# A change to a kernel

A Trainium2 kernel in raw Bass. Each change is traced through the code before it is run; then its result is given, and at the end why.

## The inputs

From the reference program:

~~~python
D_MODEL = 1024
BATCH = 1
SEQ = 256
DEPTH = 1
CTX_LEN = 256
GRID_W = 64
A_HEADS = 4
A_DK = 128
A_DV = 128
A_KW = A_HEADS * A_DK
A_VW = A_HEADS * A_DV
A_CHUNK = 64
B_GROUPS = 4
B_GW = 128
B_W = B_GROUPS * B_GW
B_CHUNK = 2 * GRID_W
D_FF = -(-8 * D_MODEL // (3 * 256)) * 256
N_MOD = 6
EPS = 1e-6
CTX_STATE_COLS = 2 * A_KW + A_VW
SPLIT_IDX = (A_KW, 2 * A_KW, 2 * A_KW + A_VW, 3 * A_KW + A_VW, 3 * A_KW + 2 * A_VW,
             3 * A_KW + 2 * A_VW + B_W, 3 * A_KW + 2 * A_VW + 2 * B_W,
             3 * A_KW + 2 * A_VW + 2 * B_W + D_MODEL)
IN_COLS = 3 * A_KW + 2 * A_VW + 2 * B_W + 2 * D_MODEL
DEPTH_2 = 2
N_MIXERS = 2
N_SB_LAYERS = (DEPTH_2 + 1) // 2
N_MLA_LAYERS = DEPTH_2 // 2
Q_BLOCK = 128
SB_HEADS = 16
SB_HEAD_DIM = D_MODEL // SB_HEADS
MLA_HEADS = 16
MLA_Q_LORA = 256
MLA_KV_LORA = 128
MLA_NOPE_DIM = 64
MLA_ROPE_DIM = 32
MLA_V_DIM = 64
ROPE_THETA = 10000.0
D_FF_2 = 2816
FFN_RESIDUAL_WEIGHT = 0.5
N_NORMS_PER_LAYER = 6
def setup_inputs(seed=0):
    out = dict(first_inputs(seed))
    for name, value in second_inputs(seed + 1).items():
        if name != "x":
            out[name + "_2"] = value
    return out
def setup_inputs(seed=0):
    import zlib
    import numpy as np
    out = dict(_drawn_inputs(seed))
    spreads = {}
    factors = {'ctx': 4.762,
     'c_ctx': 6.229,
     'b_mod': 3.159,
     'g_norm_a': 2.827,
     'ln_v_g': 5.714,
     'ln_v_b': 36.357,
     'b_s': 3.184,
     'mla_q_norm_2': 3.235}
    for name, (base, spread) in spreads.items():
        noise = np.random.default_rng([zlib.crc32(name.encode()), seed]).standard_normal(out[name].shape)
        drawn = base * np.exp(spread * noise) if base else spread * noise
        out[name] = __import__('jax').numpy.asarray(drawn.astype(out[name].dtype))
    for name, factor in factors.items():
        out[name] = (out[name] * factor).astype(out[name].dtype)
    return out
~~~

## The kernel

This version passes the check below. Parts that the changes do not touch are left out, as marked.

~~~python
from contextlib import ExitStack
import concourse.bass as bass
# ... lines 3 to 8 stand in the diff
AX = mybir.AxisListType.X
P = 128
T = 256
D = 1024
KD = D // P
FT = 22
# ... lines 15 to 18 left out
UP = 44
FFN = {0: 0, 1: 1, 3: 2, 4: 3, 6: 4}
NEG = -1e30
MW = 448
PARTS = {"fg": 1, "up": 4, "sbv": 4, "mla": 4, "mod": 1, "down": 1, "wo": 1, "sbo": 1, "mlao": 1}
C_ID, C_ONE, C_TRI, C_NEG, C_INV, C_SGN, C_SEL, C_END = 0, 128, 256, 384, 512, 513, 514, 516
# ... lines 25 to 53 left out
    def sig(self, kind, *of):
        n = self.count[kind] = self.count.get(kind, 0) + 1
        assert self.value.setdefault((kind, *of), n) == n, (kind, of)
        return (self.sems.get(kind), 1)
    def at(self, kind, *of):
        return (self.sems[kind], self.value[kind, *of]) if self.known else (None, 0)
# ... lines 60 to 63 left out
class Ring:
    def __init__(self, tiles):
        self.tiles, self.place = tiles, {}
        self.restart()
    def restart(self):
        self.i, self.free, self.held = 0, {}, set()
    def take(self, name, free):
        n = len(self.tiles)
        while self.i % n in self.held:
            self.i += 1
        z, self.i = self.i % n, self.i + 1
        before = self.free.get(z)
        self.place[name], self.free[z] = z, free
        return self.tiles[z], before
    def hold(self, name):
        self.held.add(self.place[name])
    def release(self, name):
        self.held.remove(self.place[name])
    def of(self, name):
        return self.tiles[self.place.get(name, 0)]
# ... lines 84 to 92 left out
    def wait_ge(self, sem, value):
        if sem is not None and self.met.get(sem.num, 0) < value:
            self.met[sem.num] = value
            self.eng.wait_ge(sem, value)
def build(nc, a, out):
    plan = weight_plan()
    chunk = {(kind, i): j for j, (kind, i, _) in enumerate(plan)}
    ctx = ExitStack()
    with ctx:
# ... lines 102 to 110 left out
        CST = fixed("CST", C_END)
# ... lines 112 to 114 left out
        MOD = fixed("MOD", 96, shape=[P, 48, 2])
# ... lines 116 to 118 left out
        RP = fixed("RP", 16, shape=[P, 8, 2])
# ... lines 120 to 133 left out
        TA = tmp("TA", 7, T, 2)
        SS = at_("SS", [P, 12, P], tmp_at)
        SL = tmp("SL", 0, T, 2)
        GG = tmp("GG", 2, T, 2)
        Y = tmp("Y", 4, 512, 2)
        PB = (base[0] + 31) // 32 * 32
        KB = 1024
        def ph(name, kb, shape, dt=F32):
            return at_(name, shape, PB + int(kb * KB), dt)
        BANK = Ring([ctx.enter_context(nc.psum_tensor(f"PS{i}", [P, 512], F32)) for i in range(8)])
        IDN = CST[:, C_ID:C_ID + 128]
        ONE = CST[:, C_ONE:C_ONE + 128]
        TRI = CST[:, C_TRI:C_TRI + 128]
        NEGM = CST[:, C_NEG:C_NEG + 128]
# ... lines 148 to 157 left out
        MR = Ring([at_(f"MR{i}", [P, T], tmp_at + 9216 + 1024 * i) for i in range(2)])
# ... lines 159 to 207 left out
        XN = Ring([ph(f"XN{i}", 64 + 4 * i, [P, 1024]) for i in range(2)])
        TN = Ring([ph(f"TN{i}", 72 + 2 * i, [P, 512]) for i in range(2)])
# ... lines 210 to 217 left out
        QK = Ring([ph(f"QK{i}", 40 + 2 * i, [P, 2, T]) for i in range(2)])
        AB = Ring([ph(f"AB{i}", 60 + 1.5 * i, [P, 384]) for i in range(4)])
        LNB = Ring([ph(f"LNB{i}", 66 + 1.5 * i, [P, 384]) for i in range(4)])
        SPB = Ring([ph(f"SPB{i}", 72 + 1.5 * i, [P, 384]) for i in range(4)])
        AW = Ring([ph(f"AW{i}", 78 + 1.5 * i, [P, 384]) for i in range(4)])
        NU = ph("NU", 57, [P, 2, P], F32R)
        SPH = Ring([ph(f"SPH{i}", 44 + 1.5 * i, [P, 384], F32R) for i in range(4)])
        SPL = Ring([ph(f"SPL{i}", 50 + 1.5 * i, [P, 384], F32R) for i in range(4)])
        RK = ph("RK", 58, [P, T])
        COS = ph("COS", 64, [P, T])
# ... lines 228 to 242 stand in the diff
        CL = ph("CL", 83, [P, 3, T], F32R)
        KR = ph("KR", 86, [P, T])
# ... lines 245 to 255 stand in the diff
        LB = lambda i: LBV[:, 32 + i:33 + i]
        OMLB = lambda i: LBV[:, 40 + i:41 + i]
        L = lambda i: LBV[:, 8 * i:8 * i + 8]
        def two(t):
            return t.rearrange("p (a b) -> p a b", a=2)
        def four(t):
# ... lines 262 to 269 stand in the diff
            c = S_NG2 + (layer * 6 + i) * 8 + k
            return SM[:, c:c + n]
        V = Values()
        sig, at = V.sig, V.at
# ... lines 274 to 287 left out
        def after(name):
            return at(*name) if name else (None, 0)
        def gated_of(v, j):
            n = FFN[v] * FT // 2 + j
            return n, n % 2, 16 * (n // 2 + 1)
        def gated_before(n):
            return tuple(FFN)[n // (FT // 2)], n % (FT // 2)
        def bank(name, free):
            tile, before = BANK.take(name, free)
            return tile, after(before)
# ... lines 298 to 303 left out
        def pe_program(pe, e):
# ... lines 305 to 321 left out
            def gate_step(src, k, *tiles):
# ... lines 323 to 326 left out
                for i in tiles:
# ... lines 328 to 332 left out
                    for t in range(2):
                        o_ = b[:, t * T:(t + 1) * T]
# ... lines 335 to 385 left out
            def mod_chunk(i, w, come):
# ... lines 387 to 389 left out
                for k in range(KD):
                    p0 = k % 4 * 32
# ... lines 392 to 435 left out
            def gla_scores(dr):
# ... lines 437 to 440 left out
                for h in range(4):
                    for n in range(4):
                        p0 = 64 * (n % 2)
# ... lines 444 to 455 left out
            def gla_states(dr):
# ... lines 457 to 463 left out
                for h in range(4):
                    for z, n in enumerate([0, 1, 2] if dr == 0 else [3, 2, 1]):
                        p0, t = 64 * (n % 2), n // 2
# ... lines 467 to 580 left out
            def turn(b, h, z):
                o_, empty = bank(("xt", b, h, z), ("tn", b, h, z) if b else ("tn1", h) if z else ("tn", 0, h, 1))
# ... lines 583 to 588 left out
            def wide(name, kind, i, h, free, lh, ll, first, last):
                w, wl, split = weights(kind, i)
                pe.wait_ge(*split)
                if first:
                    for n in range(2):
                        o_, empty = bank((*name, h, n), free(n))
# ... lines 595 to 601 left out
            def narrow(name, kind, i, h, free, first, last, n=512):
                w, wl, split = weights(kind, i)
                pe.wait_ge(*split)
                if first:
                    o_, empty = bank(name, free)
                    pe.wait_ge(*empty)
                o_ = BANK.of(name)
# ... lines 609 to 632 left out
            def out_step(name, kind, xh, xl, low, free):
                def step(p, h):
                    pe.wait_ge(*low(p, h))
                    m = wide((name,), kind, p, h, lambda n: free(h, n), xh[:, p, h * P:(h + 1) * P],
                             xl[:, p, h * P:(h + 1) * P], p == 0, p == KD - 1)
                    if h or p == KD - 1:
                        m.then_inc(*sig(name, p, h))
                        used[chunk[kind, p]] = (name, p, h)
                return step
# ... lines 642 to 670 left out
            def rows_spread(b):
                o_, empty = bank(("rk", b), ("rkc", b))
# ... lines 673 to 679 left out
            def sb_back(h):
                p0 = 64 * (h % 2)
# ... lines 682 to 689 left out
                e.matmul(b[p0:p0 + 64, 128:256], v(1), aw[:, 256:384], start=False, stop=True,
                         skip_group_check=True).then_inc(*sig("sbo", h))
            def sb_mid(h):
# ... lines 693 to 695 left out
                for z, ring in enumerate((SPH, SPL)):
                    sp = ring.of(("sp", h))
                    e.matmul(b[:, 0:384], NU[:, 0, :], sp[:, 0:384], start=False, stop=False, skip_group_check=True)
                    m = e.matmul(b[:, 128:256], NU[:, 1, :], sp[:, 256:384], start=False, stop=(z == 1),
                                 skip_group_check=True)
                m.then_inc(*sig("sbm", h))
            def sb_scores(h):
                p0, qk = 64 * (h % 2), QK.of(("qk", h // 2))
# ... lines 704 to 708 left out
                e.matmul(b[:, 256:384], kT(1), qk[p0:p0 + 64, 0, P:T], start=False, stop=False,
                         skip_group_check=True).then_inc(*sig("sbs", h))
# ... lines 711 to 736 left out
            o_, empty = bank(("ktab",), ("act", "ktab"))
# ... lines 738 to 748 left out
            def latents_turned(h):
                o_, empty = bank(("ct", h), ("kr", h))
# ... lines 751 to 755 left out
            def keys(h, z):
                w, wl, split = weights("mlakv", 0)
                o_, empty = bank(("kk", h, z), ("kf", h, z, 1))
# ... lines 759 to 767 left out
            def values(h):
# ... lines 769 to 772 left out
                for n in range(2):
                    o_, empty = bank(("vl", h, n), ("dve" if n else "act", "vl", h))
                    c = slice(n * 512, (n + 1) * 512)
                    pe.wait_ge(*empty)
                    three(o_[:, :], CH[:, 2, hs], CL[:, 2, hs], w[:, c], wl[:, c], True,
                          True).then_inc(*sig("vl", h, n))
                used[chunk["mlakv", 1]] = ("vl", h, 1)
            def queries(x):
                o_, empty = bank(("mq", x), ("qf", x))
                pe.wait_ge(*at("cl", 1))
                pe.wait_ge(*empty)
                for y in range(2):
                    c = slice((2 * x + y) % 8 * P, (2 * x + y) % 8 * P + P)
                    for k in range(2):
                        w, wl, split = weights("mlaq", x // 4 * 2 + k)
                        pe.wait_ge(*split)
                        m = three(o_[:, y * T:(y + 1) * T], w[:, c], wl[:, c], CH[:, k, :], CL[:, k, :], k == 0, k == 1)
                m.then_inc(*sig("mq", x))
                used[chunk["mlaq", x // 4 * 2]] = used[chunk["mlaq", x // 4 * 2 + 1]] = ("mq", x)
            def scores(h, i):
                o_, empty = bank(("ms", h, i), ("ex", h, i, 1 if h else 3))
# ... lines 794 to 798 left out
                for y in range(2 if h else 4):
                    x, n = (2 * i + y, T) if h else (4 * i + y, P)
                    e.matmul(o_[:, y * n:(y + 1) * n], QF[:, x, h * P:(h + 1) * P], KF[:, x, 0:n], start=(y == 0),
                             stop=False, skip_group_check=True)
                if h:
# ... lines 804 to 815 stand in the diff
                m.then_inc(*sig("mt", h, i))
# ... lines 817 to 843 stand in the diff
                if p == 3:
                    turn(5, 1, 0)
                    turn(5, 1, 1)
                if p == 6:
# ... lines 848 to 869 left out
            mixed(0, 0)
            weights_turned(0, 1)
            scores(0, 3)
            scores(1, 0)
# ... lines 874 to 895 stand in the diff
                    BANK.hold(("mlao_", 0, 1))
                mixed(1, i - 1)
                if i < 8:
                    weights_turned(1, i)
                if i < 6:
                    scores(1, i + 2)
            mlao_step(7, 0)
# ... lines 903 to 910 stand in the diff
            ffn(6)
        def act_program(ac, e):
            cursor = [0]
            def split(last):
                while cursor[0] <= min(last, len(plan) - 1):
# ... lines 916 to 921 left out
                    e.activation(WH[s][:, 0:c], RAW[s][:, 0:c], ACT.Copy).then_inc(*sig("hi", j))
# ... lines 923 to 925 left out
            def rows_in(n):
                e.dma_start(GROW[n % 2][:, :], a["grow"][n:n + 1, :].to_broadcast([P, D])).then_inc(s_grow[n % 2], 16)
            def roots(nm, src, ready):
                ac.wait_ge(*ready)
                for t in range(2):
                    m = e.activation(JK[:, t, :], src[:, t, :], ACT.Square, accum_out=SSQ[nm][:, t:t + 1])
                m.then_inc(*sig("act", "sq", nm))
                ac.wait_ge(*at("act", "sq", nm))
                e.activation(RS[nm], SSQ[nm], ACT.Sqrt, bias=EPSV, scale=1.0 / D).then_inc(*sig("act", "rs", nm))
            def rows_kept(nm):
                ac.wait_ge(*at("rx", nm))
                e.activation(RB[nm][:, :], BANK.of(("rx", nm))[:, 0:T], ACT.Copy).then_inc(*sig("act", "rb", nm))
            def halves(k):
                ac.wait_ge(*at("dve", "hn", k))
                e.activation(HH[:, k, :], XF[:, k, :], ACT.Identity, bias=MOD[:, k, 0:1], scale=1.0).then_inc(*sig("hh", k))
            def context_halves(k):
                ac.wait_ge(*at("dve", "hcn", k))
                e.activation(HCH[:, k, :], XC[:, k, :], ACT.Identity, bias=MOD[:, k, 1:2],
                             scale=1.0).then_inc(*sig("hch", k))
            def mod_rows(i):
                mr, before = MR.take(("mr", i), ("modt", i))
                ac.wait_ge(*at("modp", i))
                ac.wait_ge(*after(before))
                e.activation(mr[:, :], BANK.of(("modp", i))[:, 0:T], ACT.Copy).then_inc(*sig("act", "mr", i))
# ... lines 950 to 956 left out
            e.activation(LBV[:, 8:24], LBV[:, 8:24], ACT.Exp).then_inc(*sig("act", "lb e"))
# ... lines 958 to 982 left out
            for c in range(2):
                for src, dst in enumerate((VTX, VTC)):
                    ac.wait_ge(*at("vt", src, c))
                    e.activation(dst[:, :, c * 256:(c + 1) * 256], two(BANK.of(("vt", src, c))[:, :]),
                                 ACT.Copy).then_inc(*sig("vc", src, c))
                split_to("win", 4 + c)
            for i in range(3):
                e.dma_start(ROW[:, i, :], a["rows"][i:i + 1, :].to_broadcast([P, 512])).then_inc(s_row, 16)
# ... lines 991 to 1122 left out
            def square_of(b, h, n):
# ... lines 1124 to 1127 left out
                elif b >= 2:
                    banks, end = block_end(b, h)
                    ac.wait_ge(*(at("y", b, h, 1) if n else end))
                    e.activation(JUNK[:, n * 512:(n + 1) * 512], BANK.of(banks[n])[:, :], ACT.Square,
                                 accum_out=sta[:, n:n + 1]).then_inc(*sig("sq", b, h, n))
            def root(b, h):
# ... lines 1134 to 1137 left out
                e.activation(sta[:, 3:4], s, ACT.Sqrt, bias=EPS4 if half else EPSV,
                             scale=(4.0 if half else 1.0) / D).then_inc(*sig("rq", b, h))
            def scaled(h):
                tn, o_ = TN.of(("tn", 0, h, 1)), BANK.of(("xt", 0, h, 1))
# ... lines 1142 to 1145 left out
                for y in range(4):
                    c = slice(y * P, (y + 1) * P)
                    m = e.activation(tn[:, c], o_[:, c], ACT.Identity, scale=VEC[:, 44 + y:45 + y],
                                     bias=MOD[:, 28 + y, 0:1])
# ... lines 1150 to 1159 left out
            def scale_of_input(b, h):
# ... lines 1161 to 1164 left out
                e.activation(sta[:, 6:7], sta[:, 5:6], ACT.Sqrt, bias=EPSV, scale=1.0 / D).then_inc(*sig("rq", b, h, "x"))
# ... lines 1166 to 1182 left out
            def boundary(b, c0, between=None):
                if b < 2:
                    split(c0 + 3)
                square_of(b, 0, 0)
                if b == 6:
                    between()
                square_of(b, 0, 1)
                root(b, 0)
                if b == 6:
                    split(c0 + 2)
                    turned(b, 0, 0)
                    turned(b, 0, 1)
                    split(c0 + 4)
                elif b < 7:
                    split(c0 + 4)
                    turned(b, 0, 0)
                    if b > 1:
                        turned(b, 0, 1)
                square_of(b, 1, 0)
                if b < 2:
                    turned(b, 0, 1)
                square_of(b, 1, 1)
                root(b, 1)
                if b < 7:
                    split(c0 + 6)
                    scale_of_input(b, 0)
                    turned(b, 1, 0)
                    turned(b, 1, 1)
                    if b == 5:
                        between()
                    scale_of_input(b, 1)
                ac.wait_ge(*at("x", b, 1, 1))
                for n in {1: (3, 4)}.get(b, (b + 3,)):
                    if n < 9:
                        rows_in(n)
            def gate(v, j, h):
                sl, before = SL.take(("sl", v, j, h), ("gg", v, j, h))
                ac.wait_ge(*at("up", v, 4 * j + 3, h))
                ac.wait_ge(*after(before))
                g = BANK.of(("up", v, j, h))[:, 0:T]
                if v:
                    ac.wait_ge(*at("rr", v, h, "x"))
                    m = e.activation(sl[:, :], g, ACT.Silu, scale=RP[:, v, h:h + 1])
# ... lines 1226 to 1228 left out
            def gated(v, j):
                _, z, come = gated_of(v, j)
                ac.wait_ge(s_back[z], come)
                e.activation(GH[:, j, :, :, :].rearrange("p h t (a i) -> p h (t a) i", a=4),
                             RG[z][:, :, :, :].rearrange("p q h i -> p h q i"), ACT.Copy).then_inc(*sig("gh", v, j))
            def ffn(v):
                e.preload_act_table_set("silu_and_others")
                c0 = chunk["up", UP * FFN[v]]
                for p in range(UP + FT):
# ... lines 1238 to 1245 left out
                    if p == UP + 7:
                        if v == 3:
                            angles()
                        e.preload_act_table_set("sqrt_and_others")
            def angles():
                ac.wait_ge(*at("dve", "ang", 7))
                e.activation(SIN[:, :], ANG[:, :], ACT.Sin).then_inc(*sig("act", "sin"))
# ... lines 1253 to 1260 stand in the diff
            before_first_ffn(chunk["up", 0])
            ffn(0)
            boundary(1, chunk["up", UP])
            ffn(1)
            boundary(2, chunk["sbv", 0])
            def values_kept(n, h):
                ac.wait_ge(*at("sv", 4 * n + 3, h))
                ac.wait_ge(*at("rr", 2, h, "x"))
                e.activation(VT[:, h, n * 512:(n + 1) * 512], BANK.of(("sv", n, h))[:, :], ACT.Copy,
                             scale=RP[:, 2, h:h + 1]).then_inc(*sig("svc", n, h))
            def rows_kept_of(b, dst):
                ac.wait_ge(*at("rk", b))
                e.activation(dst[:, :], BANK.of(("rk", b))[:, 0:T], ACT.Copy).then_inc(*sig("rkc", b))
# ... lines 1274 to 1283 left out
            def heads_out(pr, done):
                ac.wait_ge(*done)
                e.activation(OH[:, pr, :], BANK.of(("sbo", pr))[:, 0:T],
                             ACT.Copy).then_inc(*sig("oh", 2, pr))
            for pr in range(10):
                if 1 <= pr <= 8:
                    hs = (2 * pr - 2, 2 * pr - 1)
                    for h in hs:
                        ab, before = AB.take(("ab", h), ("ln", h))
                        ac.wait_ge(*at("sbs", h))
                        ac.wait_ge(*after(before))
                        e.activation(ab[:, :], BANK.of(("sbs", h))[:, 0:384], ACT.Abs).then_inc(*sig("ab", h, 0))
                    for h in hs:
                        ab = AB.of(("ab", h))
                        ac.wait_ge(*at("ab", h, 0))
                        e.activation(ab[:, :], ab[:, :], ACT.Exp, scale=-1.0).then_inc(*sig("ab", h, 1))
                    for h in hs:
                        ln, before = LNB.take(("ln", h), ("sp_", h))
                        ac.wait_ge(*at("ab", h, 1))
                        ac.wait_ge(*after(before))
                        e.activation(ln[:, :], AB.of(("ab", h))[:, :], ACT.Ln, bias=ONE[:, 0:1]).then_inc(*sig("ln", h))
                ahead = chunk["sbqk", 0] + min(2 * pr + max(5, min(pr + 2, 9)), 26)
                split(ahead - 2)
                if 1 <= pr <= 8:
                    for h in hs:
                        hi, before = SPH.take(("sp", h), ("sbm", h))
                        ac.wait_ge(*at("spm", h, 1))
                        ac.wait_ge(*after(before))
                        e.activation(hi[:, :], SPB.of(("sp_", h))[:, :], ACT.Copy).then_inc(*sig("sph", h))
# ... lines 1313 to 1315 left out
                if 1 <= pr <= 8:
                    for h in hs:
                        aw, before = AW.take(("aw", h), ("sbo", h))
                        ac.wait_ge(*at("sbm", h))
                        ac.wait_ge(*after(before))
                        e.activation(aw[:, :], BANK.of(("sbs", h))[:, 0:384], ACT.Exp).then_inc(*sig("aw", h))
            e.preload_act_table_set("sqrt_and_others")
            boundary(3, chunk["up", UP * FFN[3]])
            e.dma_start(POS[:, :], a["pos"].to_broadcast([P, T])).then_inc(s_pos, 16)
            ffn(3)
            boundary(4, chunk["up", UP * FFN[4]])
            ffn(4)
            def latents(h):
                b, nrm = BANK.of(("mp", h)), NRM[:, h, :]
                ac.wait_ge(*at("mp", 3, h))
                ac.wait_ge(*at("lat", h, "scale"))
                e.activation(JUNK[:, 0:256], b[:, 0:256], ACT.Square, scale=nrm[:, 0:1], accum_out=nrm[:, 2:3])
                e.activation(JUNK[:, 256:384], b[:, 256:384], ACT.Square, scale=nrm[:, 1:2],
                             accum_out=nrm[:, 3:4]).then_inc(*sig("lsq", h))
                ac.wait_ge(*at("lsq", h))
                e.activation(nrm[:, 4:6], nrm[:, 2:4], ACT.Sqrt, bias=EPSV, scale=1.0).then_inc(*sig("lrq", h))
            def latents_turned(h):
                hs = slice(h * P, (h + 1) * P)
                ac.wait_ge(*at("cg", h))
                e.activation(KR[:, hs], BANK.of(("ct", h))[:, 384:512], ACT.Copy, scale=MSC).then_inc(*sig("kr", h))
                e.activation(CH[:, :, hs], TN.of(("cg", h))[:, 0:384].rearrange("p (a b) -> p a b", a=3),
                             ACT.Copy).then_inc(*sig("ch", h))
            def keys_kept(h, z):
                hs = slice(h * P, (h + 1) * P)
                ac.wait_ge(*at("kk", h, z))
                for y in range(2):
                    r = NOPE[y]
                    e.activation(KF[r, 8 * z + y:8 * z + 8:2, hs], four(BANK.of(("kk", h, z))[r, :]), ACT.Copy,
                                 scale=MSC).then_inc(*sig("kf", h, z, y))
            def rope_kept(g):
                ac.wait_ge(*at("kr", 1))
                for y in range(2):
                    r = ROPE[y]
                    m = e.activation(KF[r, 4 * g + y:4 * g + 4:2, :], KR[r, :].unsqueeze(1).to_broadcast([64, 2, T]),
                                     ACT.Copy)
# ... lines 1356 to 1383 stand in the diff
                ac.wait_ge(*at("pe", "ktab"))
                e.activation(KTAB[:, :, :], two(BANK.of(("ktab",))[:, 0:T])[:, :, 64:128],
                             ACT.Copy).then_inc(*sig("act", "ktab"))
                latents(0)
            boundary(5, chunk["mla", 0], first_latents)
# ... lines 1389 to 1402 left out
            weighed(0, 0)
            rope_kept(2)
            weighed(0, 1)
            weights_turned(0, 0)
            rope_kept(3)
            weighed(0, 2)
# ... lines 1409 to 1438 stand in the diff
            cursor = [0]
            def split(last):
                while cursor[0] <= min(last, len(plan) - 1):
                    j = cursor[0]
# ... lines 1443 to 1447 left out
                    e.tensor_tensor(WL[s][:, 0:c], RAW[s][:, 0:c], WH[s][:, 0:c].bitcast(F32),
                                    ALU.subtract).then_inc(*sig("lo", j))
# ... lines 1450 to 1452 left out
            def inverse_of(nm):
                dv.wait_ge(*at("act", "rs", nm))
                e.reciprocal(RS[nm], RS[nm]).then_inc(*sig("dve", "r", nm))
            rows = []
            def mod_added(i):
                dv.wait_ge(*at("modt", i))
                b = BANK.of(("modt", i))
                if i // 4 in (2, 5):
                    n, c = i // 4 // 3, slice(i % 4 * T, i % 4 * T + T)
                    dv.wait_ge(s_grow[n], 16)
                    e.tensor_tensor(GROW[n][:, c], b[:, 0:T], GROW[n][:, c], ALU.add).then_inc(*sig("mod", i))
                else:
                    c0, step = (i, KD) if i in FIRST else (2 * i, 1)
                    e.tensor_tensor(MOD[:, c0:c0 + step + 1:step, :], two(b[:, 0:4]),
                                    SM[:, S_BMOD + c0:S_BMOD + c0 + step + 1:step].unsqueeze(2).to_broadcast([P, 2, 2]),
# ... lines 1468 to 1471 left out
            def mod_rows(i):
# ... lines 1473 to 1475 left out
                dv.wait_ge(*after(before))
# ... lines 1477 to 1504 left out
            def low(k):
                dv.wait_ge(*at("hh", k))
                e.scalar_tensor_tensor(HL[:, k, :], XF[:, k, :], MOD[:, k, 0:1], HH[:, k, :].bitcast(F32), ALU.add,
                                       ALU.subtract).then_inc(*sig("hl", k))
            def context_low(k):
                dv.wait_ge(*at("hch", k))
                e.scalar_tensor_tensor(HCL[:, k, :], XC[:, k, :], MOD[:, k, 1:2], HCH[:, k, :].bitcast(F32), ALU.add,
                                       ALU.subtract).then_inc(*sig("hcl", k))
# ... lines 1513 to 1521 left out
            e.tensor_tensor(L(2), g1, L(0), ALU.subtract).then_inc(*sig("dve", "lb", 1))
# ... lines 1523 to 1876 left out
            def boundary(b, c0, between=None):
# ... lines 1878 to 1978 left out
            def angles():
# ... lines 1980 to 1995 left out
                dv.wait_ge(*at("act", "mask"))
# ... lines 1997 to 2015 left out
            def heads_out(pr):
                dv.wait_ge(*at("oh", 2, pr))
                e.tensor_tensor(OL[:, pr, :], BANK.of(("sbo", pr))[:, 0:T],
                                OH[:, pr, :].bitcast(F32), ALU.subtract).then_inc(*sig("ol", 2, pr))
            for pr in range(10):
                if 1 <= pr <= 8:
                    for h in (2 * pr - 2, 2 * pr - 1):
                        sp, before = SPB.take(("sp_", h), ("spl", h))
                        dv.wait_ge(*at("ln", h))
                        dv.wait_ge(*after(before))
                        e.scalar_tensor_tensor(sp[:, :], BANK.of(("sbs", h))[:, 0:384], 0.0, LNB.of(("ln", h))[:, :],
                                               ALU.max, ALU.add).then_inc(*sig("sp_", h))
                    for h in (2 * pr - 2, 2 * pr - 1):
                        lo, before = SPL.take(("sp", h), ("sbm", h))
                        dv.wait_ge(*at("sph", h))
                        dv.wait_ge(*after(before))
                        e.tensor_tensor(lo[:, :], SPB.of(("sp_", h))[:, :], SPH.of(("sp", h))[:, :].bitcast(F32),
                                        ALU.subtract).then_inc(*sig("spl", h))
                if pr < 8:
# ... lines 2035 to 2038 left out
                    dv.wait_ge(*after(before))
# ... lines 2040 to 2047 left out
            boundary(4, chunk["up", UP * FFN[4]])
            ffn(4)
            def latents(h):
                b, nrm, rp = BANK.of(("mp", h)), NRM[:, h, :], RP[:, 5, h:h + 1]
                dv.wait_ge(*at("lrq", h))
                e.reciprocal(nrm[:, 6:8], nrm[:, 4:6]).then_inc(*sig("lat", h, "inverse"))
# ... lines 2054 to 2062 left out
                e.tensor_tensor(four(CN[:, h, 384:512]), KRT[:, h, 0:32].unsqueeze(1).to_broadcast([P, 4, 32]),
                                KRT[:, h, 32:64].unsqueeze(1).to_broadcast([P, 4, 32]),
                                ALU.add).then_inc(*sig("cn", h, 3))
            def latents_gained(h):
                cg, before = TN.take(("cg", h), ("cl", h))
                dv.wait_ge(*at("ct", h))
                dv.wait_ge(*after(before))
                e.tensor_tensor(cg[:, 0:384].rearrange("p (a b) -> p a b", a=3),
                                BANK.of(("ct", h))[:, 0:384].rearrange("p (a b) -> p a b", a=3),
                                bc(SM[:, S_QN:S_QN + 3], P), ALU.mult).then_inc(*sig("cg", h))
            def latents_low(h):
                hs = slice(h * P, (h + 1) * P)
                dv.wait_ge(*at("ch", h))
                e.tensor_tensor(CL[:, :, hs], TN.of(("cg", h))[:, 0:384].rearrange("p (a b) -> p a b", a=3),
# ... lines 2077 to 2084 stand in the diff
                e.tensor_tensor(QF[:, 2 * x:2 * x + 2, :], two(BANK.of(("mq", x))[:, :]), TAB[:, :, :],
                                ALU.mult).then_inc(*sig("qf", x))
            def greatest(h, i):
                mx, before = MX.take(("mx", h, i), ("ex", h, i, 1 if h else 3))
                dv.wait_ge(*at("ms", h, i))
# ... lines 2090 to 2113 stand in the diff
            split(chunk["mlaq", 1])
            latents(1)
            latents_gained(1)
            latents_low(1)
            values_kept_of(0, 1)
            split(chunk["mlaq", 3])
            values_kept_of(1, 1)
            for x in range(2):
                queries(x)
            queries(2)
            queries(3)
            greatest(0, 0)
# ... lines 2126 to 2159 stand in the diff
            def causal(dst, step, pattern, compare):
                return e.affine_select(out=dst, in_=dst, compare_op=compare, fill=0.0, base=0, pattern=pattern,
                                       channel_multiplier=-step)
            for dr in range(2):
                s = 1 if dr == 0 else -1
                po.wait_ge(*at("gsc", dr))
                for z, p0 in enumerate((0, 64)):
                    causal(SC[p0:p0 + 64, :, :].rearrange("p h (a b) -> p (h a) b", a=2), s, [[0, 8], [s, 64]],
                           ALU.is_ge).then_inc(*sig("gm", dr, z))
            for pr in range(1, 9):
                for h in (2 * pr - 2, 2 * pr - 1):
                    po.wait_ge(*at("sp_", h))
                    for z, o in enumerate((0, 256)):
                        causal(SPB.of(("sp_", h))[:, o:o + P], 1, [[1, P]], ALU.is_gt).then_inc(*sig("spm", h, z))
                for h in (2 * pr - 2, 2 * pr - 1):
                    po.wait_ge(*at("aw", h))
                    for z, o in enumerate((0, 256)):
                        causal(AW.of(("aw", h))[:, o:o + P], 1, [[1, P]], ALU.is_gt).then_inc(*sig("awm", h, z))
# ... lines 2178 to 2239 left out
def kernel(**inputs):
# ... lines 2241 to 2289 left out
    up = [g["w_up"][0]] + list(g["ffn_w_in_2"].reshape(4, D, 2 * FT * P))
# ... lines 2291 to 2334 left out
~~~

## The check

Each version is built for the chip and then run in the instruction-level simulator with its race detector on. The run must end, and the outputs must be finite and agree with the reference within bounds. A version can fail by a data race, a semaphore race, a deadlock, NaN or inf, wrong values, a read of memory that it has not written, or a refusal by the build. The simulator fills memory that was never written with NaN and refuses most reads of bytes that still belong to an earlier tile.

## Change 1, to the kernel above

~~~diff
--- before.py
+++ after.py
@@ -3,6 +3,7 @@
 from concourse import mybir
 F32 = mybir.dt.float32
 F32R = mybir.dt.float32r
+BF16 = mybir.dt.bfloat16
 I32 = mybir.dt.int32
 ALU = mybir.AluOpType
 ACT = mybir.ActivationFunctionType
@@ -228,15 +229,14 @@
         SIN = ph("SIN", 65, [P, T])
         POS, ANG, NN, NM = (ph(n, 66 + i, [P, T], I32 if i == 0 else F32)
                             for i, n in enumerate(("POS", "ANG", "NN", "NM")))
-        IDNR = ph("IDNR", 60.5, [P, P], F32R)
-        NEGR = ph("NEGR", 61, [P, P], F32R)
+        IDNB = ph("IDNB", 60.5, [P, P], BF16)
+        NEGB = ph("NEGB", 61, [P, P], BF16)
         KTAB = ph("KTAB", 61.5, [P, 2, 64])
         TAB = ph("TAB", 62, [P, 2, T])
         KF = ph("KF", 16, [P, 16, T])
         QF = ph("QF", 32, [P, 16, T])
-        VA = ph("VA", 48, [P, 2, 16 * 65])
+        VA = ph("VA", 48, [P, 2, 1024])
         CN = ph("CN", 56.5, [P, 2, 512])
-        OT = ph("OT", 0, [P, 2, 1024])
         PX = Ring([ph(f"PX{i}", 8 + 2 * i, [P, 512]) for i in range(4)])
         MOH = ph("MOH", 64, [P, 8, T], F32R)
         CH = ph("CH", 80, [P, 3, T], F32R)
@@ -245,11 +245,11 @@
         MOL = ph("MOL", 80, [P, 8, T], F32R)
         PT = Ring([ph(f"PT{i}", 88 + 2 * i, [P, 512]) for i in range(3)])
         MX = Ring([ph(f"MX{i}", 94 + i / 32, [P, 4]) for i in range(6)])
-        RD = Ring([ph(f"RD{i}", 94.25 + i / 32, [P, 4]) for i in range(4)])
+        SU = Ring([ph(f"SU{i}", 94.25 + i / 32, [P, 4]) for i in range(4)])
         NRM = ph("NRM", 94.5, [P, 2, 8])
         KRT = ph("KRT", 94.75, [P, 2, 64])
         KD_ = at_("KD_", [P, 4, T], x_at + 12288)
-        RINGS = (SPH, SPL, TA, MR, BANK, QK, AB, LNB, SPB, AW, PX, PT, MX, RD, SL, GG, Y, XN, TN)
+        RINGS = (SPH, SPL, TA, MR, BANK, QK, AB, LNB, SPB, AW, PX, PT, MX, SU, SL, GG, Y, XN, TN)
         MSC = 1.0 / 96 ** 0.5
         ROPE = (slice(64, 128), slice(0, 64))
         NOPE = (slice(0, 64), slice(64, 128))
@@ -262,8 +262,6 @@
             return t.rearrange("p (a b) -> p a b", a=4)
         def c16(t):
             return t[:, :, :].rearrange("p h (n c) -> p (h n) c", c=64)
-        def heads_of(va, h, n):
-            return va[:, h, n * 520:(n + 1) * 520].rearrange("p (a b) -> p a b", b=65)[:, :, 0:64]
         def bc(v, n=64):
             return v.unsqueeze(2).to_broadcast([P, v.shape[1], n])
         def G2(layer, i, k, n):
@@ -804,12 +802,12 @@
                     masked = o_[:, :].rearrange("p (a b c) -> p a b c", a=2, b=2)[:, :, 1, :]
                 else:
                     masked = four(o_[:, :])
-                e.matmul(masked, IDNR[:, :], NEGR[:, :].unsqueeze(1).to_broadcast([P, 2 if h else 4, P]), start=False,
+                e.matmul(masked, IDNB[:, :], NEGB[:, :].unsqueeze(1).to_broadcast([P, 2 if h else 4, P]), start=False,
                          stop=True, skip_group_check=True).then_inc(*sig("ms", h, i))
             def weights_turned(h, i):
                 o_, empty = bank(("mt", h, i), ("pt", h, i))
                 px = PX.of(("px", h, i))
-                pe.wait_ge(*at("ex", h, i, 1 if h else 3))
+                pe.wait_ge(*at("pn", h, i))
                 pe.wait_ge(*empty)
                 for y in range(4):
                     m = e.transpose(o_[:, y * P:(y + 1) * P], px[:, y * P:(y + 1) * P], IDN)
@@ -817,27 +815,20 @@
             def mixed(h, i):
                 g = i // 2 if h else i
                 if h == 0 or i % 2 == 0:
-                    o_, empty = bank(("mo", h, g), ("ot", h, g))
+                    o_, empty = bank(("mo", h, g), ("ol", 5, h, g))
                     pe.wait_ge(*empty)
                 o_, pt = BANK.of(("mo", h, g)), PT.of(("pt", h, i))
                 pe.wait_ge(*at("pt", h, i))
                 pe.wait_ge(*at("act", "vl", h))
                 pe.wait_ge(*at("dve", "vl", h))
-                first = h == 0 or i % 2 == 0
                 for y in range(2 if h else 4):
                     x = 2 * i + y if h else 4 * i + y
+                    p0, c = 64 * (x % 2), x % 4 // 2 * P
                     for t in range(h + 1):
-                        m = e.matmul(o_[:, x % 4 * 65:x % 4 * 65 + 65], pt[:, (y * (h + 1) + t) * P:(y * (h + 1) + t + 1) * P],
-                                     VA[:, t, x * 65:x * 65 + 65], start=(first and y == 0 and t == 0), stop=(t == h),
-                                     skip_group_check=True)
+                        m = e.matmul(o_[p0:p0 + 64, c:c + P], VA[:, t, x * 64:x * 64 + 64],
+                                     pt[:, (y * (h + 1) + t) * P:(y * (h + 1) + t + 1) * P], start=(t == 0),
+                                     stop=(t == h), skip_group_check=True)
                 m.then_inc(*sig("mo", h, i))
-            def mixed_turned(h, z):
-                o_, empty = bank(("ott", h, z), ("ol", 5, h, z))
-                pe.wait_ge(*at("ot", h, 2 * z + 1))
-                pe.wait_ge(*empty)
-                for y in range(4):
-                    m = e.transpose(o_[:, y * P:(y + 1) * P], OT[:, h, (4 * z + y) * P:(4 * z + y + 1) * P], IDN)
-                m.then_inc(*sig("ott", h, z))
             for p in range(8):
                 if p < 4:
                     mla_step(p, 0)
@@ -874,22 +865,17 @@
             mixed(0, 1)
             weights_turned(0, 2)
             scores(1, 1)
-            mixed_turned(0, 0)
             mixed(0, 2)
             weights_turned(0, 3)
             weights_turned(1, 0)
             scores(1, 2)
-            mlao_step = out_step("mlao_", "mlao", MOH, MOL, lambda p, h: at("ol", 5, h, p // 4),
+            mlao_step = out_step("mlao_", "mlao", MOH, MOL, lambda p, h: at("ol", 5, h, p // 2),
                                  lambda h, n: ("x", 6, h, 0))
             mixed(0, 3)
             mixed(1, 0)
             weights_turned(1, 1)
             scores(1, 3)
             for i in range(2, 9):
-                if i == 3:
-                    mixed_turned(0, 1)
-                if i == 6:
-                    mixed_turned(1, 0)
                 mlao_step(i - 2, 0)
                 if i == 2:
                     BANK.hold(("mlao_", 0, 0))
@@ -903,8 +889,6 @@
             BANK.release(("mlao_", 0, 0))
             BANK.release(("mlao_", 0, 1))
             for k in range(8):
-                if k == 1:
-                    mixed_turned(1, 1)
                 mlao_step(k, 1)
                 if 4 <= k <= 5:
                     turn(6, 0, k - 4)
@@ -1253,8 +1237,8 @@
                 e.activation(NN[:, :], ANG[:, :], ACT.Abs).then_inc(*sig("act", "abs"))
                 ac.wait_ge(*at("act", "abs"))
                 e.activation(COS[:, :], NN[:, :], ACT.Sin, bias=PIV, scale=-1.0).then_inc(*sig("act", "cos"))
-                e.activation(IDNR[:, :], IDN, ACT.Copy)
-                e.activation(NEGR[:, :], NEGM, ACT.Copy).then_inc(*sig("act", "mask"))
+                e.activation(IDNB[:, :], IDN, ACT.Copy)
+                e.activation(NEGB[:, :], NEGM, ACT.Copy).then_inc(*sig("act", "mask"))
             e.preload_act_table_set("sqrt_and_others")
             for p in range(KD):
                 split(chunk["wo", 0] + p + AHEAD)
@@ -1356,28 +1340,29 @@
                 m.then_inc(*sig("kr_", g))
             def values_kept_of(h, n):
                 ac.wait_ge(*at("vl", h, n))
-                ac.wait_ge(*at("dve", "v ones"))
-                e.activation(heads_of(VA, h, n), BANK.of(("vl", h, n))[:, :].rearrange("p (a b) -> p a b", b=64),
+                e.activation(VA[:, h, n * 512:(n + 1) * 512], BANK.of(("vl", h, n))[:, :],
                              ACT.Copy).then_inc(*sig("act", "vl", h))
             def weighed(h, i):
                 px, before = PX.take(("px", h, i), ("mt", h, i))
+                su, empty = SU.take(("su", h, i), ("pn", h, i))
                 b, mx = BANK.of(("ms", h, i)), MX.of(("mx", h, i))
                 ac.wait_ge(*at("mx", h, i))
                 ac.wait_ge(*after(before))
+                ac.wait_ge(*after(empty))
                 n = T if h else P
                 for y in range(2 if h else 4):
                     s = slice(y * n, (y + 1) * n)
-                    e.activation(px[:, s], b[:, s], ACT.Exp, bias=mx[:, y:y + 1],
-                                 scale=1.0).then_inc(*sig("ex", h, i, y))
+                    e.activation(px[:, s], b[:, s], ACT.Exp, bias=mx[:, y:y + 1], scale=1.0,
+                                 accum_out=su[:, y:y + 1]).then_inc(*sig("ex", h, i, y))
             def weights_turned(h, i):
                 pt, before = PT.take(("pt", h, i), ("mo", h, i))
                 ac.wait_ge(*at("mt", h, i))
                 ac.wait_ge(*after(before))
                 e.activation(pt[:, :], BANK.of(("mt", h, i))[:, :], ACT.Copy).then_inc(*sig("pt", h, i))
-            def mixed_turned(h, z):
-                ac.wait_ge(*at("ott", h, z))
-                e.activation(MOH[:, 4 * z:4 * z + 4, h * P:(h + 1) * P], four(BANK.of(("ott", h, z))[:, :]),
-                             ACT.Copy).then_inc(*sig("oh", 5, h, z))
+            def mixed_kept(h, g):
+                ac.wait_ge(*at("mo", h, 2 * g + 1 if h else g))
+                e.activation(MOH[:, 2 * g:2 * g + 2, h * P:(h + 1) * P], two(BANK.of(("mo", h, g))[:, 0:T]),
+                             ACT.Copy).then_inc(*sig("oh", 5, h, g))
             def mlao_split(i):
                 split(chunk["mlao", 0] + i)
             def first_latents():
@@ -1409,30 +1394,32 @@
             weights_turned(0, 1)
             weighed(0, 3)
             mlao_split(0)
+            mixed_kept(0, 0)
             weighed(1, 0)
             weights_turned(0, 2)
             weighed(1, 1)
-            mixed_turned(0, 0)
+            mixed_kept(0, 1)
             weights_turned(0, 3)
             weights_turned(1, 0)
+            mixed_kept(0, 2)
             weighed(1, 2)
             mlao_split(1)
             weights_turned(1, 1)
             weighed(1, 3)
+            mixed_kept(0, 3)
             for i in range(2, 8):
-                if i == 3:
-                    mixed_turned(0, 1)
-                if i == 6:
-                    mixed_turned(1, 0)
+                if i in (4, 6):
+                    mixed_kept(1, i // 2 - 2)
                 if i >= 6:
                     mlao_split(i)
                 weights_turned(1, i)
                 if i < 6:
                     mlao_split(i)
                     weighed(1, i + 2)
+            mixed_kept(1, 2)
             e.preload_act_table_set("sqrt_and_others")
             split(chunk["up", UP * FFN[6] + 1])
-            boundary(6, chunk["up", UP * FFN[6]], lambda: mixed_turned(1, 1))
+            boundary(6, chunk["up", UP * FFN[6]], lambda: mixed_kept(1, 3))
             ffn(6)
             boundary(7, None)
         def dve_program(dv, e):
@@ -2077,8 +2064,7 @@
                                 CH[:, :, hs].bitcast(F32), ALU.subtract).then_inc(*sig("cl", h))
             def values_kept_of(h, n):
                 dv.wait_ge(*at("vl", h, n))
-                e.tensor_copy(heads_of(VA, h, n),
-                              BANK.of(("vl", h, n))[:, :].rearrange("p (a b) -> p a b", b=64)).then_inc(*sig("dve", "vl", h))
+                e.tensor_copy(VA[:, h, n * 512:(n + 1) * 512], BANK.of(("vl", h, n))[:, :]).then_inc(*sig("dve", "vl", h))
             def queries(x):
                 dv.wait_ge(*at("mq", x))
                 dv.wait_ge(*at("dve", "tab"))
@@ -2090,24 +2076,22 @@
                 dv.wait_ge(*after(before))
                 v = (two if h else four)(BANK.of(("ms", h, i))[:, :])
                 e.tensor_reduce(mx[:, 0:2 if h else 4], v, AX, ALU.max, negate=True).then_inc(*sig("mx", h, i))
-            def mixed(h, g):
-                rd, before = RD.take(("rd", h, g), ("ot", h, g))
-                v = BANK.of(("mo", h, g))[:, 0:260].rearrange("p (a b) -> p a b", b=65)
-                dv.wait_ge(*at("mo", h, 2 * g + 1 if h else g))
-                dv.wait_ge(*after(before))
-                e.reciprocal(rd[:, :], v[:, :, 64]).then_inc(*sig("rd", h, g))
-                dv.wait_ge(*at("rd", h, g))
-                e.tensor_tensor(four(OT[:, h, g * T:(g + 1) * T]), v[:, :, 0:64], bc(rd[:, :], 64),
-                                ALU.mult).then_inc(*sig("ot", h, g))
-            def mixed_turned(h, z):
-                s = (slice(4 * z, 4 * z + 4), slice(h * P, (h + 1) * P))
-                dv.wait_ge(*at("oh", 5, h, z))
-                e.tensor_tensor(MOL[:, s[0], s[1]], four(BANK.of(("ott", h, z))[:, :]), MOH[:, s[0], s[1]].bitcast(F32),
-                                ALU.subtract).then_inc(*sig("ol", 5, h, z))
+            def weighed(h, i):
+                px, su = PX.of(("px", h, i)), SU.of(("su", h, i))
+                n = 2 if h else 4
+                dv.wait_ge(*at("ex", h, i, n - 1))
+                e.reciprocal(su[:, 0:n], su[:, 0:n]).then_inc(*sig("dve", "su", h, i))
+                dv.wait_ge(*at("dve", "su", h, i))
+                p = (two if h else four)(px[:, :])
+                e.tensor_tensor(p, p, bc(su[:, 0:n], 512 // n), ALU.mult).then_inc(*sig("pn", h, i))
+            def mixed_kept(h, g):
+                s = (slice(2 * g, 2 * g + 2), slice(h * P, (h + 1) * P))
+                dv.wait_ge(*at("oh", 5, h, g))
+                e.tensor_tensor(MOL[:, s[0], s[1]], two(BANK.of(("mo", h, g))[:, 0:T]), MOH[:, s[0], s[1]].bitcast(F32),
+                                ALU.subtract).then_inc(*sig("ol", 5, h, g))
             def mlao_split(i):
                 split(chunk["mlao", 0] + i)
             boundary(5, chunk["mla", 0], lambda: latents(0))
-            e.memset(VA[:, :, 64:16 * 65:65], 1.0).then_inc(*sig("dve", "v ones"))
             scale_of_latents(1)
             latents_gained(0)
             latents_low(0)
@@ -2126,34 +2110,39 @@
             queries(4)
             queries(5)
             greatest(0, 1)
+            weighed(0, 0)
             queries(6)
             queries(7)
             greatest(0, 2)
-            mixed(0, 0)
+            weighed(0, 1)
             greatest(0, 3)
+            weighed(0, 2)
             greatest(1, 0)
-            mixed(0, 1)
             mlao_split(0)
+            mixed_kept(0, 0)
+            weighed(0, 3)
             greatest(1, 1)
-            mixed_turned(0, 0)
-            mixed(0, 2)
+            weighed(1, 0)
+            mixed_kept(0, 1)
             greatest(1, 2)
-            mixed(0, 3)
+            mixed_kept(0, 2)
+            weighed(1, 1)
             mlao_split(1)
             greatest(1, 3)
-            for i in range(2, 9):
-                if i == 3:
-                    mixed_turned(0, 1)
-                if i == 6:
-                    mixed_turned(1, 0)
-                if i % 2 == 0:
-                    mixed(1, i // 2 - 1)
+            weighed(1, 2)
+            mixed_kept(0, 3)
+            for i in range(2, 8):
+                if i in (4, 6):
+                    mixed_kept(1, i // 2 - 2)
                 if i < 6:
                     greatest(1, i + 2)
-                if i < 8:
-                    mlao_split(i)
+                    weighed(1, i + 1)
+                mlao_split(i)
+                if i == 5:
+                    weighed(1, 7)
+            mixed_kept(1, 2)
             split(chunk["up", UP * FFN[6] + 1])
-            boundary(6, chunk["up", UP * FFN[6]], lambda: mixed_turned(1, 1))
+            boundary(6, chunk["up", UP * FFN[6]], lambda: mixed_kept(1, 3))
             ffn(6)
             boundary(7, None)
         def pool_program(po, e):
~~~

### Trace

1. The diff, hunk by hunk.
- `BF16` is added.
- `IDNR`, `NEGR` (F32R) become `IDNB`, `NEGB` (BF16) at 60.5 and 61 KB. `VA` goes from 16*65 to 1024 columns. `OT` goes.
- Ring `RD` becomes `SU`, same place. `heads_of` goes.
- PE: the mask matmul takes the bf16 pair. `weights_turned` waits on a new kind `pn`. `mixed` writes `[64, 128]` blocks of a bank freed by `("ol", 5, h, g)`. `mixed_turned`, with its bank takes, goes. `mlao_step` waits on `ol` at p//2.
- ACT: the mask tiles are written as bf16, `weighed` gains `accum_out=su`, and `mixed_kept` replaces `mixed_turned` at new places.
- DVE: `weighed` divides `px` in place, `mixed_kept` writes `MOL`, and the main order changes.

2. Are the bf16 operands legal and large enough? `IDNB` is 256 bytes at 60.5 KB and `NEGB` 256 bytes at 61 KB, inside the old 512-byte places. Both matmul operands are bf16 and the output is the fp32 bank. Identity ones are exact and -1e30 fits bf16's exponent range. ACT writes both under their new names, and the second carries the `mask` signal. Closed.

3. Does `mixed` put each head where `MOH` needs it? Head x=5 gives p0=64, c=0, group 1, so `MOH[64:128, 2, ...]`, which is features 320..383, that is 5*64. Head 15 gives p0=64, c=128, group 3, chunk 7, correct. `VA[:, t, x*64:x*64+64]` is the 128×64 stationary operand and `pt` the 128×128 moving one, so the output is 64×128 as written.

4. Can one `start` spoil another head's sum? For h=1 the order is t=0 with start, then t=1, then the next head. The Trainium skill's PSUM page says `first_mm` clears bits over the bank and written quadrants but leaves data. Each pair is complete before the next start, so finished heads only keep their data. Closed.

5. Is `px` ordered? ACT writes it and signals `ex`. DVE waits for the last `ex`, computes the reciprocal of `su`, waits on its own `("dve", "su", h, i)`, multiplies and signals `pn`. PE waits `pn` before transposing, and ACT rewrites the slot only after `mt`. `SU` is reused after `pn`. For h=1, `two(px)` has two blocks of 256 and `bc(su[:, 0:2], 256)` matches. Closed by `pe.wait_ge(*at("pn", h, i))`.

6. Is `MOL` (80..88 KB) free of `CH`, `CL`, `KR` at the earlier write `mixed_kept(0, 0)`? On DVE, `queries(7)` waits `("mq", 7)` and `values_kept_of(1, 1)` waits `("vl", 1, 1)` before it. KR's last reader, `rope_kept(3)`, sits before ACT's `mixed_kept(0, 3)`, whose signal DVE awaits before writing chunks 6 and 7. `MOH` covers COS and SIN. The `queries` that wait on `tab` precede the first `pn` on DVE, so ACT's write behind `mo(0,0)` follows that wait. What orders it against XN is not printed.

7. The removed transposes also removed takes from the 8-bank ring. Does every take still find its bank freed by something that can run? Numbering the printed takes on PE from `mixed(0, 0)`:
1 mo00, 2 mt01, 3 ms03, 4 ms10, 5 mo01, 6 mt02, 7 ms11, 8 mo02, 9 mt03, 10 mt10, 11 ms12, 12 mo03, 13 mo(1,0), 14 mt11, 15 ms13, 16 and 17 the two `mlao_` halves (then held), 18 mt12, 19 ms14, 20 mo(1,1), 21 mt13.
Each take waits for the one eight before it.

8. First trips. Take 9 (mt03) waits mo00's `ol(5,0,0)`. ACT issues `mixed_kept(0, 0)` after `weighed(0, 3)`, which needs ms03, take 3. DVE issues its part before `weighed(0, 3)`. No cycle.
Take 13 waits mo01's `ol(5,0,1)`: ACT's `mixed_kept(0, 1)` follows `weighed(1, 1)`, which needs ms11, take 7. No cycle.
Take 16 waits `ol(5,0,2)`: ACT has passed `weights_turned(1, 0)`, needing mt10, take 10. DVE's turn comes after `greatest(1, 2)`, needing take 11. No cycle.
Take 20 waits mo03's `ol(5,0,3)`: ACT has passed `weighed(1, 3)`, which needs ms13, take 15. No cycle.

9. Take 21 is `weights_turned(1, 3)` in trip i=3. Eight before it is take 13, mo(1,0). Do the held banks shift this? Takes 16 and 17 are held only once taken, and takes 18 to 21 use the next four banks in turn, so no held bank is met. If an unseen hold were still in force, mo(1,0)'s bank would come round sooner, at mo(1,1) or earlier, which is still before `weights_turned(1, 3)`.
So PE waits for `("ol", 5, 1, 0)` before issuing mt13. This value lies after `ol(5,0,3)` in DVE order, and no earlier PE wait has reached it, so `met` does not drop the wait.

10. Who gives `ol(5,1,0)`? DVE's `mixed_kept(1, 0)` waits `oh(5,1,0)`, which comes from ACT's `mixed_kept(1, 0)`. In ACT's loop that stands under `if i in (4, 6): mixed_kept(1, i // 2 - 2)`, so at i=4. Before it, at i=3, ACT runs `weights_turned(1, 3)`, whose first wait is `ac.wait_ge(*at("mt", 1, 3))`.
The cycle is: PE's mt13 waits for `ol(5,1,0)`, that waits for ACT's `oh(5,1,0)`, and ACT stands in front of it waiting for mt13. The ACT stream is in order, so it cannot pass.

11. Does the former code show the count to be wrong? It took `("ott", 0, 1)` at i=3 ahead of mo(1,1). mo(1,0)'s bank then went to mo(1,1), and waited on `ot(1,0)`, which DVE gave in its trip i=2 with no ACT step between. The removed take moved mt13 onto this bank, and the new free signal goes through ACT one trip too late. The count agrees with a passing former version.

12. DVE cannot break it either. At i=3 it runs `greatest(1, 5)`, which waits ms15, issued by PE after mt13. Its own `mixed_kept(1, 0)` is at i=4 as well.

13. Weighing: layout, PSUM bits, in-place division and the checked aliases hold. The bank cycle is certain on every schedule, because all waits in it come from program order. The forecast is a hang in trip i=3 of the second query block, with PE, ACT and DVE all waiting.

Verdict before the run: it deadlocks (chance of passing: 3 in 100).

### Result

The version deadlocked.

~~~text
DeadlockException: Deadlock detected!
simulate(): machine quiescent with 53 timeline(s) still parked — deadlock:
  core 0 I-10379: parked on SemWait { wait: SyncWait { sync_type: semaphore, id: 167, ant_name: Some("s_mt"), wait_mode: sem_ge_imm, wait_value: Some(8), wait_reg: None }, receive_overhead_ns: 4 }
  core 0 I-13072: parked on SemWait { wait: SyncWait { sync_type: semaphore, id: 166, ant_name: Some("s_ms"), wait_mode: sem_ge_imm, wait_value: Some(10), wait_reg: None }, receive_overhead_ns: 7 }
  core 0 I-14564: parked on SemWait { wait: SyncWait { sync_type: semaphore, id: 169, ant_name: Some("s_mlao_"), wait_mode: sem_ge_imm, wait_value: Some(2), wait_reg: None }, receive_overhead_ns: 0 }
[cut]
~~~

## Trying a fix

Steps 9 to 12 found this fault: `s_mt` 8 is ACT's wait for `mt(1, 3)`, `s_ms` 10 is DVE's for `ms(1, 5)`. The `s_mlao_` 2 waiter is likely a weight reload; the list is cut. `mt(1, 5)` repeats the slip on `ol(5, 1, 1)`; both engines must keep earlier.

~~~diff
--- before.py
+++ after.py
@@ -1409,6 +1409,6 @@
             mixed_kept(0, 3)
             for i in range(2, 8):
-                if i in (4, 6):
-                    mixed_kept(1, i // 2 - 2)
+                if i in (3, 5):
+                    mixed_kept(1, i // 2 - 1)
                 if i >= 6:
                     mlao_split(i)
@@ -2133,6 +2133,6 @@
             mixed_kept(0, 3)
             for i in range(2, 8):
-                if i in (4, 6):
-                    mixed_kept(1, i // 2 - 2)
+                if i in (3, 5):
+                    mixed_kept(1, i // 2 - 1)
                 if i < 6:
                     greatest(1, i + 2)
~~~

Groups 0 and 1 are now kept at i=3 and i=5, before the waits for `mt(1, 3)` and `mt(1, 5)`. PE finishes `mo(1, 1)` and `mo(1, 3)` one trip earlier, so neither new wait closes a cycle. With two banks held, the later takes reuse banks freed by earlier `pt`, `ex` or `ol` signals. What remains is the left-out body of `boundary`, the changed bank rotation in `ffn(6)`, and races or wrong values that the hang hid. Chance of passing: 80 in 100.

The patched version passed the check.

The pass confirms that the two hunks together cure the cycle; neither was run alone, and the patched version was not run on a chip. The change is kept whole, and no wait or signal is added: two copies on ACT and DVE move one trip earlier. Neither run isolates the second cycle, at `mt(1, 5)`. That the `s_mlao_` waiter is a weight reload stays a guess at left-out lines. The printed code shows no other place to mend.

## Why change 1 failed

The rule comes from the code: a `BANK.take` waits for the free signal of that bank's previous user, and each engine meets its waits in program order. Before the change the copy out of `("mo", 1, 0)` was DVE's alone, and `mixed_turned(0, 1)` took a bank ahead of `("mo", 1, 1)`, which therefore got the bank of `("mo", 1, 0)` in place of `mt(1, 3)`, so no ACT step stood in this loop.

A chip would hang too, since in-order engines would meet the same waits (not run).

The trace in hindsight. Steps 7 to 10 decided it, and their recount agrees.

Step 11 holds as well: formerly mo(1, 0) was take 14 and mo(1, 1) take 22, freed by DVE's `mixed(1, 0)` at i=2.

Step 6 left the order against XN to lines not printed; the patched version's pass shows no fault there, in the simulator only. The trace stopped at the first cycle and did not follow the ring to mt(1, 5), which with two banks held takes the bank of mo(1, 1).

To carry over. When a change adds or removes takes of a shared bank ring, or routes a bank's free signal through another engine, renumber the takes and check that each freeing copy stands, on every engine it passes through, before the first wait that depends on the take reusing the bank.
